# A change to a kernel

A Trainium2 kernel in Tile. Each change is traced through the code before it is run; then its result is given, and at the end why.

## The inputs

From the reference program:

~~~python
D_MODEL = 1024
BATCH = 1
SEQ = 256
DEPTH = 1
SSM_GROUP = 16
N_SSM_GROUPS = 32
SSM_WIDTH = SSM_GROUP * N_SSM_GROUPS
SSM_STATE = 64
DT_MIN = 0.001
DT_MAX = 0.1
N_HEADS = 8
HEAD_DIM = 64
ATTN_WIDTH = N_HEADS * HEAD_DIM
MOBA_BLOCK = 256
MOBA_TOPK = 3
Q_CHUNK = 128
ROPE_THETA = 10000.0
D_FF = 2816
RMS_EPS = 1e-6
NEG_INF = -1e30
IN_WIDTH = SSM_WIDTH + 3 * ATTN_WIDTH + 2 * D_MODEL
kernel_name = "hybrid_s5_moba_macaron_block"
_drawn_inputs = setup_inputs
def setup_inputs(seed: int = 0) -> dict:
    key = jax.random.key(seed)
    ks = iter(jax.random.split(key, 40))
    def nrm(shape, scale):
        return jax.random.normal(next(ks), shape, jnp.float32) * scale
    def gain(shape):
        return 1.0 + nrm(shape, 0.01)
    G, P, Hg = N_SSM_GROUPS, SSM_STATE, SSM_GROUP
    a_im_base = jnp.pi * jnp.arange(P, dtype=jnp.float32)
    return {
        "x": nrm((BATCH, SEQ, D_MODEL), 1.0),
        "ffn1_norm": gain((DEPTH, D_MODEL)),
        "ffn1_w_gate": nrm((DEPTH, D_MODEL, D_FF), D_MODEL ** -0.5),
        "ffn1_w_up": nrm((DEPTH, D_MODEL, D_FF), D_MODEL ** -0.5),
        "ffn1_w_down": nrm((DEPTH, D_FF, D_MODEL), D_FF ** -0.5),
        "mix_norm": gain((DEPTH, D_MODEL)),
        "w_in": nrm((DEPTH, D_MODEL, IN_WIDTH), D_MODEL ** -0.5),
        "ssm_a_re": -0.5 + nrm((DEPTH, G, P), 0.01),
        "ssm_a_im": a_im_base + nrm((DEPTH, G, P), 0.01),
        "ssm_b_re": nrm((DEPTH, G, P, Hg), (2.0 * Hg) ** -0.5),
        "ssm_b_im": nrm((DEPTH, G, P, Hg), (2.0 * Hg) ** -0.5),
        "ssm_c_re": nrm((DEPTH, G, Hg, P), (2.0 * P) ** -0.5),
        "ssm_c_im": nrm((DEPTH, G, Hg, P), (2.0 * P) ** -0.5),
        "ssm_d": nrm((DEPTH, SSM_WIDTH), 1.0),
        "ssm_log_dt": jax.random.uniform(next(ks), (DEPTH, G), jnp.float32, math.log(DT_MIN), math.log(DT_MAX)),
        "glu_w": nrm((DEPTH, SSM_WIDTH, SSM_WIDTH), SSM_WIDTH ** -0.5),
        "glu_b": nrm((DEPTH, SSM_WIDTH), 0.01),
        "w_branch_ssm": nrm((DEPTH, SSM_WIDTH, D_MODEL), SSM_WIDTH ** -0.5),
        "w_branch_attn": nrm((DEPTH, ATTN_WIDTH, D_MODEL), ATTN_WIDTH ** -0.5),
        "w_out": nrm((DEPTH, D_MODEL, D_MODEL), D_MODEL ** -0.5),
        "ffn2_norm": gain((DEPTH, D_MODEL)),
        "ffn2_w_gate": nrm((DEPTH, D_MODEL, D_FF), D_MODEL ** -0.5),
        "ffn2_w_up": nrm((DEPTH, D_MODEL, D_FF), D_MODEL ** -0.5),
        "ffn2_w_down": nrm((DEPTH, D_FF, D_MODEL), D_FF ** -0.5),
        "final_norm": gain((D_MODEL,)),
    }
def setup_inputs(seed=0):
    import zlib
    import numpy as np
    out = dict(_drawn_inputs(seed))
    spreads = {}
    factors = {'ffn1_norm': 8.0,
     'mix_norm': 8.0,
     'ssm_a_re': 64.0,
     'ssm_a_im': 41.36,
     'ssm_b_re': 60.816,
     'ssm_b_im': 59.384,
     'ssm_c_re': 59.76,
     'ssm_c_im': 59.6,
     'ssm_log_dt': 43.208,
     'glu_b': 200.0,
     'ffn2_norm': 199.436,
     'final_norm': 184.773}
    for name, (base, spread) in spreads.items():
        noise = np.random.default_rng([zlib.crc32(name.encode()), seed]).standard_normal(out[name].shape)
        drawn = base * np.exp(spread * noise) if base else spread * noise
        out[name] = __import__('jax').numpy.asarray(drawn.astype(out[name].dtype))
    for name, factor in factors.items():
        out[name] = (out[name] * factor).astype(out[name].dtype)
    return out
~~~

## The kernel

This version passes the check below.

~~~python
import math
from contextlib import ExitStack
import numpy as np
import concourse.bass as bass
import concourse.tile as tile
from concourse import mybir
from concourse._compat import with_exitstack
F32 = mybir.dt.float32
F32R = mybir.dt.float32r
I32 = mybir.dt.int32
AF = mybir.ActivationFunctionType
ALU = mybir.AluOpType
AX = mybir.AxisListType
PSUM = bass.MemoryType.PSUM
T = 256
D = 1024
KD = D // 128
FF = 2816
KF = FF // 128
SW = 512
NH = 8
HD = 64
NGP = 16
NC = 64
UT = 8
RB = 5
FH1, FH2 = 2, 1
RMS_EPS = 1e-6
NEG = -1e30
MAGIC = 12582912.0
TWO_PI = 2.0 * math.pi
C1 = 6.28125
C2 = math.floor((TWO_PI - C1) * 2.0 ** 18) / 2.0 ** 18
C3 = TWO_PI - C1 - C2
PI_LO = 3.1415925
TURN = 6.283185
EXP_C = [1.9875691500e-4, 1.3981999507e-3, 8.3334519073e-3, 4.1665795894e-2, 1.6666665459e-1, 5.0000001201e-1, 1.0]
RSQRT_MAGIC = float(0x5F1FFFF9)
RSQRT_A = 0.703952253
RSQRT_B = 2.38924456
_COLS = {}
_off = 0
for _n, _w in (("ident", 128), ("mask", 128), ("cos", T), ("sin", T), ("chunk", NC), ("eye32", 32),
               ("glub", 4), ("d", 4), ("are", NGP), ("aim", NGP), ("ldt", NGP)):
    _COLS[_n] = (_off, _off + _w)
    _off += _w
CONST_W = _off
@with_exitstack
def hybrid_layer(ctx: ExitStack, tc: tile.TileContext, xT, wst, consts, bc, out):
    nc = tc.nc
    V, S, G, PE = nc.vector, nc.scalar, nc.gpsimd, nc.tensor
    NU = wst.shape[0]
    cp = ctx.enter_context(tc.tile_pool(name="cp", bufs=1))
    ring = ctx.enter_context(tc.tile_pool(name="ring", bufs=RB))
    stg = ctx.enter_context(tc.tile_pool(name="stg", bufs=4))
    ev = ctx.enter_context(tc.tile_pool(name="ev", bufs=2))
    ps_m = ctx.enter_context(tc.tile_pool(name="ps_m", bufs=3, space=PSUM))
    ps_s = ctx.enter_context(tc.tile_pool(name="ps_s", bufs=2, space=PSUM))
    ps_a = ctx.enter_context(tc.tile_pool(name="ps_a", bufs=3, space=PSUM))
    ctx.enter_context(tc.manual_schedule())
    def tt(out, a, b, op=ALU.mult, eng=None):
        (eng or V).tensor_tensor(out=out, in0=a, in1=b, op=op)
    def ts(out, a, s1, op0, s2=None, op1=None, eng=None):
        if op1 is None:
            (eng or V).tensor_scalar(out=out, in0=a, scalar1=s1, scalar2=None, op0=op0)
        else:
            (eng or V).tensor_scalar(out=out, in0=a, scalar1=s1, scalar2=s2, op0=op0, op1=op1)
    def stt(out, a, s, b, op0, op1):
        V.scalar_tensor_tensor(out=out, in0=a, scalar=s, in1=b, op0=op0, op1=op1)
    def act(out, a, func=AF.Copy, **kw):
        S.activation(out=out, in_=a, func=func, **kw)
    xg = cp.tile([128, 4 * KD + KD * T], F32, name="xg")
    gn = xg[:, 0:4 * KD].rearrange("p (a k) -> p a k", a=4)
    x = xg[:, 4 * KD:].rearrange("p (k t) -> p k t", k=KD)
    cst = cp.tile([128, CONST_W], F32, name="cst")
    def const(n):
        return cst[:, _COLS[n][0]:_COLS[n][1]]
    ident = const("ident")
    ones = cp.tile([128, 128], F32, name="ones")
    V.memset(ones, 1.0)
    warm = cp.tile([128, 1], F32, name="warm")
    act(warm, ones[:, 0:1], AF.Silu)
    halfpi = cp.tile([128, 1], F32, name="halfpi")
    V.memset(halfpi, math.pi / 2)
    inv = cp.tile([128, T], F32, name="inv")
    inv_tm = cp.tile([128, 2], F32, name="inv_tm")
    nrm = cp.tile([128, 2, 2], F32, name="nrm")
    acc = cp.tile([128, T], F32, name="acc")
    staged, split = {}, {}
    state = {"load": 0, "hi": 0, "lo": 0, "back": 0, "at": -1}
    LA = RB - 1
    def cuts(n):
        return [0, 256, 512, 1024] if n == 0 else [0, 512, 1024] if n == 1 else [0, 1024]
    def load(n, i):
        if i == 0:
            staged[n] = stg.tile([128, UT * 128], F32, name="stage", tag="stage")
        c = slice(*cuts(n)[i:i + 2])
        nc.sync.dma_start(out=staged[n][:, c], in_=wst[n, :, c])
    def hi(n, i):
        if i == 0:
            split[n] = [ring.tile([128, UT * 128], F32R, name="wh", tag="wh"), None]
            split.pop(n - RB, None)
        c = slice(*cuts(n)[i:i + 2])
        act(split[n][0][:, c], staged[n][:, c])
    def lo(n, i):
        if i == 0:
            split[n][1] = ring.tile([128, UT * 128], F32R, name="wl", tag="wl")
        c = slice(*cuts(n)[i:i + 2])
        tt(split[n][1][:, c], staged[n][:, c], split[n][0][:, c], ALU.subtract)
    def load_to(u):
        while state["load"] <= min(u, NU - 1):
            load(state["load"], 0)
            state["load"] += 1
    def split_hi(u):
        while state["hi"] <= min(u, NU - 1):
            load_to(state["hi"])
            hi(state["hi"], 0)
            state["hi"] += 1
    def split_lo(u):
        while state["lo"] <= min(u, NU - 1):
            split_hi(state["lo"])
            lo(state["lo"], 0)
            staged.pop(state["lo"])
            state["lo"] += 1
    deferred = []
    hooks = {}
    def weight(n, cnt=1):
        u, s = divmod(n, UT)
        if u > state["at"]:
            state["at"] = u
            split_hi(u + LA - state["back"])
            split_lo(u + LA - 1 - state["back"])
            load_to(u + LA + 2)
            while deferred:
                deferred.pop(0)()
            if u in hooks:
                hooks.pop(u)()
        h, lo = split[u]
        return h[:, s * 128:(s + cnt) * 128], lo[:, s * 128:(s + cnt) * 128]
    pos = [0]
    def mm3(ps, n, xh, xl, start, stop):
        wh, wl = weight(n)
        PE.matmul(ps, wh, xh, start=start, stop=False)
        PE.matmul(ps, wh, xl, start=False, stop=False)
        PE.matmul(ps, wl, xh, start=False, stop=stop)
    def gemm(xh, xl, nk, ps=None):
        if ps is None:
            ps = ps_m.tile([128, T], F32, name="mm", tag="mm")
        for k in range(nk):
            mm3(ps, pos[0] + k, xh[:, k, :], xl[:, k, :], k == 0, k == nk - 1)
        pos[0] += nk
        return ps
    xh = cp.tile([128, KD, T], F32R, name="xh")
    xl = cp.tile([128, KD, T], F32R, name="xl")
    def split_x(k, g):
        act(xh[:, k, :], x[:, k, :], scale=gn[:, g, k:k + 1])
        stt(xl[:, k, :], x[:, k, :], gn[:, g, k:k + 1], xh[:, k, :], ALU.mult, ALU.subtract)
    def square(k, first, last=False):
        dst = acc if first else ev.tile([128, T], F32, name="sq", tag="sq")
        act(dst, x[:, k, :], AF.Square)
        if not first:
            tt(acc, acc, dst, ALU.add, eng=V if last else G)
    def norm(extra=None):
        pss = [ps_a.tile([128, 1], F32, name="nps", tag="at") for _ in range(2)]
        terms = [acc] if extra is None else [acc, extra]
        for n, a in enumerate(terms):
            for i in range(2):
                for o in (0, 64):
                    PE.matmul(pss[i][o:o + 64, :], a[:, i * 128 + o:i * 128 + o + 64], ones[:, 0:1],
                              start=n == 0, stop=n == len(terms) - 1)
        v, t, y = nrm[:, 0, :], nrm[:, 1, :], inv_tm
        for i in range(2):
            ts(v[:, i:i + 1], pss[i], 1.0 / D, ALU.mult, RMS_EPS, ALU.add)
        ts(y.bitcast(I32), v.bitcast(I32), -0.5, ALU.mult, RSQRT_MAGIC, ALU.add)
        tt(t, y, y)
        tt(t, t, v)
        stt(y, t, RSQRT_B, y, ALU.subtract, ALU.mult)
        tt(t, y, y)
        stt(t, t, RSQRT_A * RSQRT_A, v, ALU.mult, ALU.mult)
        ts(v, t, -0.375 * RSQRT_A, ALU.mult, 1.25 * RSQRT_A, ALU.add)
        tt(v, v, t)
        stt(y, v, 1.875 * RSQRT_A, y, ALU.subtract, ALU.mult)
    def spread(copy=True):
        dg = ev.tile([128, 2, 128], F32, name="dg", tag="sq")
        ps = ps_a.tile([128, T], F32, name="ips", tag="at")
        for i in range(2):
            ts(dg[:, i, :], ident, inv_tm[:, i:i + 1], ALU.mult)
        PE.matmul(ps, ones, dg.rearrange("p a b -> p (a b)"), start=True, stop=True)
        act(inv, ps)
        return ps
    def psum(i):
        if i % 2:
            return ps_a.tile([128, T], F32, name="mma", tag="at")
        return ps_m.tile([128, T], F32, name="mm", tag="mm")
    def ffn(pool, bg, parts, norm_at, done):
        kh = KF // parts
        for f in range(parts):
            ah = pool.tile([128, kh, T], F32R, name="ah", tag="ah")
            al = pool.tile([128, kh, T], F32R, name="al", tag="al")
            def finish(j, gs, up):
                tt(gs, gs, up)
                act(ah[:, j, :], gs)
                deferred.append(lambda o=al[:, j, :], a=gs, b=ah[:, j, :]: tt(o, a, b, ALU.subtract))
            def gated(gp):
                gs = ev.tile([128, T], F32, name="gs", tag="gs")
                tt(gs, gp, inv)
                act(gs, gs, AF.Silu)
                return gs
            for j in range(kh):
                if f == 0 and j < 2:
                    if j == 0:
                        first = [psum(i) for i in range(4)]
                        for k in range(KD):
                            for i in range(4):
                                mm3(first[i], pos[0], xh[:, k, :], xl[:, k, :], k == 0, k == KD - 1)
                                pos[0] += 1
                            if k == norm_at:
                                norm()
                        if norm_at is None:
                            norm()
                        spread()
                    gs = gated(first[2 * j])
                    finish(j, gs, first[2 * j + 1])
                else:
                    gs = gated(gemm(xh, xl, KD, psum(0)))
                    finish(j, gs, gemm(xh, xl, KD, psum(1)))
                bg(1.5)
            for m in range(KD):
                ps = gemm(ah, al, kh)
                t = ev.tile([128, T], F32, name="dn", tag="sg")
                stt(t, ps, 0.5, inv, ALU.mult, ALU.mult)
                tt(x[:, m, :], t, x[:, m, :], ALU.add)
                if f == parts - 1:
                    done(m)
                bg(0.8)
    def s5_build(pool, tab):
        bct = pool.tile([128, 4, NGP, 32], F32, name="bct")
        def fetch():
            nc.sync.dma_start(out=cst, in_=consts)
            nc.sync.dma_start(out=bct, in_=bc.rearrange("p (a g n) -> p a g n", a=4, g=NGP))
        hooks[2] = fetch
        br, bi, cr, ci = (bct[:, i] for i in range(4))
        sm = pool.tile([128, 48, NGP], F32, name="sm")
        ki = pool.tile([128, NGP], I32, name="ki")
        names = {}
        def s(n):
            if n not in names:
                names[n] = len(names)
            return sm[:, names[n], :]
        def pts(out, a, s1, op0, s2=None, op1=None):
            ts(out, a, s1, op0, s2, op1, eng=G)
        def ptt(out, a, b, op=ALU.mult):
            tt(out, a, b, op, eng=G)
        def pstt(out, a, s1, b, op0, op1):
            pts(s("tmp"), a, s1, op0)
            ptt(out, s("tmp"), b, op1)
        def exp(dst, src):
            a, b, r, p = s("ea"), s("eb"), s("er"), s("ep")
            pts(a, src, 88.0, ALU.min, -87.0, ALU.max)
            pts(b, a, 1.0 / math.log(2.0), ALU.mult, MAGIC, ALU.add)
            pts(b, b, MAGIC, ALU.subtract)
            pstt(r, b, -0.693359375, a, ALU.mult, ALU.add)
            pstt(r, b, 2.12194440e-4, r, ALU.mult, ALU.add)
            pts(p, r, EXP_C[0], ALU.mult)
            for c in EXP_C[1:]:
                pstt(p, p, c, r, ALU.add, ALU.mult)
            pts(p, p, 1.0, ALU.add)
            pts(ki, b, 127.0, ALU.add, 8388608.0, ALU.mult)
            ptt(dst, p, ki.bitcast(F32))
        def reduce(dst, src, t):
            pts(t, src, 1.0 / TWO_PI, ALU.mult, MAGIC, ALU.add)
            pts(t, t, MAGIC, ALU.subtract)
            pstt(dst, t, -C1, src, ALU.mult, ALU.add)
            pstt(dst, t, -C2, dst, ALU.mult, ALU.add)
            pstt(dst, t, -C3, dst, ALU.mult, ALU.add)
        yield 0.0
        are, aim = const("are"), const("aim")
        dt, y, t = s("dt"), s("y"), s("t")
        exp(dt, const("ldt"))
        ptt(t, aim, dt)
        reduce(y, t, s("k"))
        phi = s("phi")
        pts(t, y, 4.0, ALU.mult)
        reduce(phi, t, s("k"))
        pts(y, y, PI_LO, ALU.min, -PI_LO, ALU.max)
        u, uh, ul = s("u"), s("uh"), s("ul")
        pts(u, phi, 1.0 / TWO_PI, ALU.mult)
        pts(uh, u, 48.0, ALU.add)
        pts(uh, uh, 48.0, ALU.subtract)
        ptt(ul, u, uh, ALU.subtract)
        yk = s("yk")
        ptt(t, are, dt)
        mag = s("mag")
        exp(mag, t)
        den = s("den")
        ptt(den, are, are)
        ptt(t, aim, aim)
        ptt(den, den, t, ALU.add)
        sn, cs = s("sn"), s("cs")
        yield 8.0
        act(yk, y, AF.Abs)
        act(sn, y, AF.Sin)
        act(cs, yk, AF.Sin, scale=-1.0, bias=halfpi)
        m2, m4 = s("m2"), s("m4")
        ptt(m2, mag, mag)
        ptt(m4, m2, m2)
        pr, pi = {}, {}
        for d in range(1, 5):
            pr[d], pi[d] = s(f"pr{d}"), s(f"pi{d}")
        ptt(pr[1], mag, cs)
        ptt(pi[1], mag, sn)
        def cmul(o, a, b):
            ptt(s("q1"), pr[a], pr[b])
            ptt(s("q2"), pi[a], pi[b])
            ptt(s("q3"), pr[a], pi[b])
            ptt(s("q4"), pi[a], pr[b])
            ptt(pr[o], s("q1"), s("q2"), ALU.subtract)
            ptt(pi[o], s("q3"), s("q4"), ALU.add)
        nr, fr, fi = s("nr"), s("fr"), s("fi")
        V.reciprocal(out=den, in_=den)
        pts(nr, pr[1], -1.0, ALU.add)
        ptt(s("q1"), nr, are)
        ptt(s("q2"), pi[1], aim)
        ptt(s("q3"), pi[1], are)
        ptt(s("q4"), nr, aim)
        ptt(s("q1"), s("q1"), s("q2"), ALU.add)
        ptt(s("q3"), s("q3"), s("q4"), ALU.subtract)
        ptt(fr, s("q1"), den)
        ptt(fi, s("q3"), den)
        cmul(2, 1, 1)
        cmul(3, 2, 1)
        cmul(4, 2, 2)
        npr, npi = {}, {}
        for d in range(1, 5):
            npr[d], npi[d] = s(f"npr{d}"), s(f"npi{d}")
            pts(npr[d], pr[d], -1.0, ALU.mult)
            pts(npi[d], pi[d], -1.0, ALU.mult)
        shape = [128, NGP, NC]
        t1 = pool.tile(shape, F32, name="t1", tag="t1")
        t2 = pool.tile(shape, F32, name="t2", tag="t2")
        ch = const("chunk")[:, None, :].to_broadcast(shape)
        C = tab.tile(shape, F32, name="rotc", tag="rotc")
        Sn = tab.tile(shape, F32, name="rots", tag="rots")
        tt(C, uh[:, :, None].to_broadcast(shape), ch)
        yield 1.2
        tt(Sn, ul[:, :, None].to_broadcast(shape), ch)
        yield 1.2
        tt(t1, C, Sn, ALU.add)
        yield 1.2
        ts(t1, t1, MAGIC, ALU.add, MAGIC, ALU.subtract)
        yield 0.7
        tt(t1, C, t1, ALU.subtract)
        yield 1.2
        tt(t1, t1, Sn, ALU.add)
        yield 1.2
        act(t2, t1, AF.Abs)
        act(Sn, t1, AF.Sin, scale=TURN)
        act(C, t2, AF.Sin, scale=-TURN, bias=halfpi)
        M4 = tab.tile(shape, F32, name="m4t", tag="m4t")
        G.tensor_copy(M4, m4[:, :, None].to_broadcast(shape))
        G.memset(M4[:, :, 0:1], 0.0)
        yield 0.1
        w = [128, NGP, 32]
        q1 = pool.tile(w, F32, name="q1", tag="t1")
        q2 = pool.tile(w, F32, name="q2", tag="t2")
        def bcast(a):
            return a[:, :, None].to_broadcast(w)
        def cpair(dst, ar, ai, br_, bi_, op):
            n = ar.shape[1]
            a1, a2 = q1[:, :n], q2[:, :n]
            tt(a1, ar, br_)
            tt(a2, ai, bi_)
            tt(dst, a1, a2, op)
        bbr = pool.tile(w, F32, name="bbr")
        bbi = pool.tile(w, F32, name="bbi")
        cpair(bbr, br, bi, bcast(fr), bcast(fi), ALU.subtract)
        yield 1.9
        cpair(bbi, bi, br, bcast(fr), bcast(fi), ALU.add)
        yield 1.9
        Rt = [tab.tile([128, NGP, 128], F32, name=f"rt{i}", tag=f"rt{i}") for i in range(2)]
        Rp = pool.tile([128, 8, 4, 32], F32, name="rp")
        CA = [tab.tile([128, NGP, 5, 32], F32, name=f"ca{i}") for i in range(2)]
        Tt = tab.tile([128, NGP, 4, 32], F32, name="tt")
        G.memset(Tt, 0.0)
        def fill_r(part, half):
            sl = slice(8 * half, 8 * half + 8)
            w8 = [128, 8, 32]
            def b8(a):
                return a[:, sl, None].to_broadcast(w8)
            for e in range(4):
                o = Rp[:, :, 3 - e, :]
                if e == 0:
                    act(o, (bbr, bbi)[part][:, sl])
                elif part == 0:
                    cpair(o, bbr[:, sl], bbi[:, sl], b8(pr[e]), b8(pi[e]), ALU.subtract)
                else:
                    cpair(o, bbr[:, sl], bbi[:, sl], b8(pi[e]), b8(pr[e]), ALU.add)
                yield 1.0 if e else 0.1
        def turn_r(part, half):
            for b in range(2):
                ps = ps_s.tile([128, 4, 128], F32, name="rps", tag="s5")
                for i in range(4):
                    PE.transpose(ps[:, i, :], Rp[:, 4 * b + i].rearrange("p a b -> p (a b)"), ident)
                g0 = 8 * half + 4 * b
                act(Rt[part][:, g0:g0 + 4, :], ps)
                yield 0.3
        g1 = pool.tile(w, F32, name="g1")
        g2 = pool.tile(w, F32, name="g2")
        def fill_c(part):
            for e in range(5):
                o = CA[part][:, :, e, :]
                if e == 0:
                    ts(o, (cr, ci)[part], 1.0 if part == 0 else -1.0, ALU.mult, eng=G)
                    continue
                ptt(g1, cr, bcast((pr, npi)[part][e]))
                ptt(g2, ci, bcast((pi, npr)[part][e]))
                ptt(o, g1, g2, (ALU.subtract, ALU.add)[part])
        fill_c(0)
        fill_c(1)
        for part in range(2):
            for half in range(2):
                yield from fill_r(part, half)
                yield 2.0
                yield from turn_r(part, half)
        kps = ps_s.tile([128, 4, 128], F32, name="kps", tag="s5")
        for j in range(4):
            for part in range(2):
                for q in range(4):
                    PE.matmul(kps[32 * q:32 * q + 32, j, :], (bbr, bbi)[part][:, 4 * j + q, :],
                              CA[part][:, 4 * j + q, 0:4, :].rearrange("p a b -> p (a b)"),
                              start=part == 0, stop=part == 1)
        yield 1.9
        ed = pool.tile([128, 4, 32], F32, name="ed")
        tt(ed, const("eye32")[:, None, :].to_broadcast([128, 4, 32]),
           const("d")[:, :, None].to_broadcast([128, 4, 32]))
        tt(kps[:, :, 0:32], kps[:, :, 0:32], ed, ALU.add)
        yield 1.9
        Tv = Tt.rearrange("p (j q) t n -> p j q (t n)", q=4)
        for q in range(4):
            for sh in range(4):
                act(Tv[32 * sh:32 * sh + 32, :, q, 32 * sh:128], kps[32 * q:32 * q + 32, :, 0:128 - 32 * sh])
            yield 0.5
        tab_out.update(C=C, S=Sn, M4=M4, Rt=Rt, CA=CA, T=Tt)
    tab_out = {}
    def mixer(pool, tab):
        C, Sn, M4, Rt, CA, Tt = (tab_out[n] for n in ("C", "S", "M4", "Rt", "CA", "T"))
        def token_major(name, side):
            acc2 = [ps_m.tile([128, 512], F32, name=name, tag="mm") for _ in range(2)]
            for k in range(KD):
                wh, wl = weight(pos[0], 4)
                for i in range(2):
                    sl = slice(i * 128, (i + 1) * 128)
                    PE.matmul(acc2[i], xh[:, k, sl], wh, start=k == 0, stop=False)
                    PE.matmul(acc2[i], xh[:, k, sl], wl, start=False, stop=False)
                    PE.matmul(acc2[i], xl[:, k, sl], wh, start=False, stop=k == KD - 1)
                pos[0] += 4
                if k in side:
                    side[k]()
            return acc2
        up = token_major("up", {2: norm})
        spread()
        cosi, sini = const("cos"), const("sin")
        U = pool.tile([128, NGP, 2, 32], F32, name="U")
        for i in range(2):
            us = pool.tile([128, 512], F32, name="us5", tag="us5", bufs=2)
            act(us, up[i], scale=inv_tm[:, i:i + 1])
            V.transpose(out=U[:, :, i, :], in_=us.rearrange("p (g n) -> p g n", g=NGP))
        Uc = U.rearrange("p g i c -> p g (i c)")
        tt(cosi, cosi, inv)
        tt(sini, sini, inv)
        Wr = pool.tile([128, NGP, NC], F32, name="Wr", tag="Wr")
        Wi = pool.tile([128, NGP, NC], F32, name="Wi", tag="Wi")
        W2r, W2i = Wr, Wi
        X = tab.tile([128, 2, NGP, NC], F32, name="X", tag="rt0")
        Xr, Xi = X[:, 0], X[:, 1]
        G.memset(Xr[:, :, 0:1], 0.0)
        G.memset(Xi[:, :, 0:1], 0.0)
        def enter_state(h):
            sl = slice(8 * h, 8 * h + 8)
            bp = [ps_s.tile([128, 8, NC], F32, name="bps", tag="s5") for _ in range(2)]
            for g2 in range(2):
                o = slice(64 * g2, 64 * g2 + 64)
                for gp in range(8):
                    for part in range(2):
                        PE.matmul(bp[part][o, gp, :], Rt[part][:, 8 * h + gp, o], Uc[:, 8 * h + gp, :],
                                  start=True, stop=True)
            t1 = pool.tile([128, 8, NC], F32, name="z1", tag="z1", bufs=2)
            t2 = pool.tile([128, 8, NC], F32, name="z2", tag="z2", bufs=2)
            tt(t1, bp[0], C[:, sl])
            tt(t2, bp[1], Sn[:, sl])
            tt(Wr[:, sl], t1, t2, ALU.add)
            t1 = pool.tile([128, 8, NC], F32, name="z1", tag="z1", bufs=2)
            t2 = pool.tile([128, 8, NC], F32, name="z2", tag="z2", bufs=2)
            tt(t1, bp[1], C[:, sl])
            tt(t2, bp[0], Sn[:, sl])
            tt(Wi[:, sl], t1, t2, ALU.subtract)
        def flat(a):
            return a.rearrange("p g c -> p (g c)")
        def scan(h):
            sl = slice(8 * h, 8 * h + 8)
            for a, b in ((Wr, W2r), (Wi, W2i)):
                V.tensor_tensor_scan(out=flat(b[:, sl]), data0=flat(M4[:, sl]), data1=flat(a[:, sl]), initial=0.0,
                                     op0=ALU.mult, op1=ALU.add)
        def leave_state(h):
            sl = slice(8 * h, 8 * h + 8)
            n = NC - 1
            for dst, a, b, op, eng in ((Xr, W2r, W2i, ALU.subtract, V), (Xi, W2i, W2r, ALU.add, G)):
                t1 = pool.tile([128, 8, NC], F32, name="z1", tag="z1", bufs=2)
                t2 = pool.tile([128, 8, NC], F32, name="z2", tag="z2", bufs=2)
                tt(t1[:, :, 0:n], a[:, sl, 0:n], C[:, sl, 0:n], eng=eng)
                tt(t2[:, :, 0:n], b[:, sl, 0:n], Sn[:, sl, 0:n], eng=eng)
                tt(dst[:, sl, 1:NC], t1[:, :, 0:n], t2[:, :, 0:n], op, eng=eng)
        yt = {}
        def s5_out(j):
            yp = ps_s.tile([128, 4, 4, 32], F32, name="yps", tag="s5")
            ypf = yp.rearrange("p g t n -> p g (t n)")
            for gg in range(4):
                for term in range(3):
                    for par in range(2):
                        gp = 2 * (4 * j + gg) + par
                        if term == 0:
                            l, r = Xr[:, gp, :], CA[0][:, gp, 1:5, :]
                        elif term == 1:
                            l, r = Xi[:, gp, :], CA[1][:, gp, 1:5, :]
                        else:
                            l, r = Uc[:, gp, :], Tt[:, gp]
                        PE.matmul(ypf[64 * par:64 * par + 64, gg, :], l, r.rearrange("p a b -> p (a b)"),
                                  start=term == 0, stop=term == 2)
            yg = pool.tile([128, 4, 4, 32], F32, name="yg", tag="us5", bufs=2)
            act(yg.rearrange("p t g n -> p g t n"), yp, AF.Gelu_apprx_tanh)
            return yg
        def s5_turn(j, yg):
            if j == 0:
                yhl = tab.tile([128, 2, 4, T], F32R, name="yhl", tag="rt1")
                yt["h"], yt["l"] = yhl[:, 0], yhl[:, 1]
                yt["f"] = pool.tile([128, 4, T], F32, name="yf", tag="qks")
            yp = ps_s.tile([128, 4, 2, 2, 32], F32, name="ytp", tag="s5")
            for t in range(4):
                PE.transpose(yp[:, t].rearrange("p a i c -> p (a i c)"), yg[:, t].rearrange("p g n -> p (g n)"), ident)
            sl = slice(2 * j, 2 * j + 2)
            for i in range(2):
                act(yt["f"][:, sl, i * 128:(i + 1) * 128].rearrange("p a (t c) -> p a t c", t=4),
                    yp[:, :, :, i, :].rearrange("p t a c -> p a t c"))
            act(yt["h"][:, sl, :], yt["f"][:, sl, :])
            tt(yt["l"][:, sl, :], yt["f"][:, sl, :], yt["h"][:, sl, :], ALU.subtract)
        raw = {}
        def qk(name):
            raw[name + "s"] = pool.tile([128, 4, T], F32, name=name + "s", tag="qks")
            if name == "q":
                raw["q"] = qz.rearrange("p (m e) t -> p m e t", e=2)[:, :, 0, :]
            else:
                raw["k"] = pool.tile([128, 4, T], F32, name="k", tag="k")
            for m in range(4):
                ps = gemm(xh, xl, KD)
                act(raw[name][:, m, :], ps)
                yield
            for b in range(4):
                o = b ^ 1
                S.dma_start(out=raw[name + "s"][32 * b:32 * b + 32], in_=raw[name][32 * o:32 * o + 32])
            yield
        qz = pool.tile([128, NH, T], F32, name="qz")
        G.memset(qz.rearrange("p (m e) t -> p m e t", e=2)[0:64, :, 1, :], 0.0)
        def rope_q(m):
            t1 = pool.tile([128, T], F32, name="r1", tag="z1", bufs=2)
            t2 = pool.tile([128, T], F32, name="r2", tag="z2", bufs=2)
            tt(t1, raw["q"][:, m, :], cosi)
            tt(t2, raw["qs"][:, m, :], sini, eng=G)
            for e in range(2):
                o = slice(64 * e, 64 * e + 64)
                tt(qz[o, 2 * m + e, :], t1[o], t2[o], ALU.add)
            G.memset(qz[64:128, 2 * m, :], 0.0)
        def rope_k(m):
            t1 = pool.tile([128, T], F32, name="r1", tag="z1", bufs=2)
            t2 = pool.tile([128, T], F32, name="r2", tag="z2", bufs=2)
            tt(t1, raw["k"][:, m, :], cosi)
            tt(t2, raw["ks"][:, m, :], sini, eng=G)
            tt(raw["k"][:, m, :], t1, t2, ALU.add)
        mask = const("mask")
        at = {}
        def scores(h):
            sp = ps_a.tile([128, 3, 128], F32, name="sps", tag="at")
            kt = raw["k"][:, h // 2, :]
            PE.matmul(sp[:, 0, :], qz[:, h, 0:128], kt[:, 0:128], start=True, stop=True)
            PE.matmul(sp[:, 1:3, :].rearrange("p a b -> p (a b)"), qz[:, h, 128:256], kt, start=True, stop=True)
            dg = sp[:, 0:3:2, :]
            tt(dg, dg, mask[:, None, :].to_broadcast([128, 2, 128]), ALU.add)
            mx = ev.tile([128, 2], F32, name="mx", tag="mx")
            V.tensor_reduce(out=mx[:, 0:1], in_=sp[:, 0, :], axis=AX.X, op=ALU.max)
            V.tensor_reduce(out=mx[:, 1:2], in_=sp[:, 1:3, :].rearrange("p a b -> p (a b)"), axis=AX.X, op=ALU.max)
            ts(mx, mx, -0.125, ALU.mult)
            pt = pool.tile([128, 3, 128], F32, name="pt", tag="pt", bufs=3)
            sm = ev.tile([128, 2], F32, name="sme", tag="sme")
            act(pt[:, 0, :], sp[:, 0, :], AF.Exp, scale=0.125, bias=mx[:, 0:1], accum_out=sm[:, 0:1])
            act(pt[:, 1:3, :].rearrange("p a b -> p (a b)"), sp[:, 1:3, :].rearrange("p a b -> p (a b)"), AF.Exp,
                scale=0.125, bias=mx[:, 1:2], accum_out=sm[:, 1:2])
            return pt, sm
        def normalise(pt, sm):
            V.reciprocal(out=sm, in_=sm)
            act(pt[:, 0, :], pt[:, 0, :], scale=sm[:, 0:1])
            act(pt[:, 1:3, :], pt[:, 1:3, :], scale=sm[:, 1:2])
        def turn_p(pt):
            pp = ps_a.tile([128, 3, 128], F32, name="ptp", tag="at")
            for b in range(3):
                PE.transpose(pp[:, b, :], pt[:, b, :], ident)
            pq = pool.tile([128, 3, 128], F32, name="pq", tag="pq", bufs=3)
            act(pq, pp)
            return pq
        def pv(m, pqs):
            op = ps_a.tile([128, T], F32, name="ops", tag="at")
            for e in range(2):
                h = 2 * m + e
                PE.matmul(op[64 * e:64 * e + 64, :], at["v"][:, 0, 64 * h:64 * h + 64],
                          pqs[e][:, 0:2, :].rearrange("p a b -> p (a b)"), start=True, stop=False)
            for e in range(2):
                h = 2 * m + e
                PE.matmul(op[64 * e:64 * e + 64, 128:256], at["v"][:, 1, 64 * h:64 * h + 64],
                          pqs[e][:, 2, :], start=False, stop=True)
            act(at["h"][:, m, :], op)
            tt(at["l"][:, m, :], op, at["h"][:, m, :], ALU.subtract)
        sgb = pool.tile([128, KD, T], F32, name="sgb")
        at["h"] = at["l"] = None
        pend, pqs, ygs = {}, {}, {}
        gq = qk("q")
        gk = qk("k")
        for m in range(3):
            next(gq)
        enter_state(0)
        next(gq)
        next(gq)
        enter_state(1)
        scan(0)
        for m in range(4):
            next(gk)
            rope_q(m)
            if m == 1:
                scan(1)
        next(gk)
        def score(h):
            pend[h] = scores(h)
        def turn(h):
            pqs[h] = turn_p(pend.pop(h)[0])
        def norm_p(h):
            normalise(*pend[h])
        def weigh(m):
            pv(m, [pqs.pop(2 * m), pqs.pop(2 * m + 1)])
        def s5(j):
            ygs[j] = s5_out(j)
        vp = token_major("vp", {1: lambda: rope_k(0), 2: lambda: rope_k(1), 3: lambda: rope_k(2), 4: lambda: rope_k(3),
                                6: lambda: score(0)})
        at["v"] = tab.tile([128, 2, 512], F32, name="vsb", tag="m4t")
        score(1)
        norm_p(0)
        for i in range(2):
            act(at["v"][:, i, :], vp[i], scale=inv_tm[:, i:i + 1])
        leave_state(0)
        leave_state(1)
        at["h"] = tab.tile([128, 4, T], F32R, name="oh", tag="rotc")
        at["l"] = tab.tile([128, 4, T], F32R, name="ol", tag="rots")
        side = {m: [] for m in range(8)}
        for m in range(8):
            if m in (3, 5, 7):
                side[m] += [(weigh, (m - 3) // 2)]
            side[m] += [(turn, m)]
            if m < 6:
                side[m] += [(score, m + 2)]
            if m < 7:
                side[m] += [(norm_p, m + 1)]
        side[4] += [(s5, 0)]
        side[5] += [(s5, 1)]
        side[6] += [(lambda h: s5_turn(h, ygs[h]), 0)]
        side[7] += [(lambda h: s5_turn(h, ygs[h]), 1)]
        for m in range(8):
            ps = gemm(xh, xl, KD)
            tt(sgb[:, m, :], ps, inv)
            for f, h in side[m]:
                f(h)
        zh = pool.tile([128, 4, T], F32R, name="zh", tag="Wr")
        zl = pool.tile([128, 4, T], F32R, name="zl", tag="Wi")
        for m in range(4):
            ps = gemm(yt["h"], yt["l"], 4)
            if m == 0:
                weigh(3)
            for q in (2 * m, 2 * m + 1):
                act(sgb[:, q, :], sgb[:, q, :], AF.Sigmoid)
            sg = ev.tile([128, T], F32, name="sg", tag="sg")
            act(sg, ps, AF.Sigmoid, bias=const("glub")[:, m:m + 1])
            tt(sg, sg, yt["f"][:, m, :])
            act(zh[:, m, :], sg)
            tt(zl[:, m, :], sg, zh[:, m, :], ALU.subtract)
        for m in range(8):
            ps = gemm(at["h"], at["l"], 4)
            tt(sgb[:, m, :], sgb[:, m, :], ps)
        gs = {}
        def gate(m):
            ps = gemm(xh, xl, KD)
            gs[m] = ev.tile([128, T], F32, name="gs", tag="gs")
            tt(gs[m], ps, inv)
            act(gs[m], gs[m], AF.Sigmoid)
        gate(0)
        for m in range(8):
            if m < 7:
                gate(m + 1)
            ps = gemm(zh, zl, 4)
            t = gs.pop(m)
            tt(t, t, ps)
            tt(sgb[:, m, :], t, sgb[:, m, :], ALU.add)
            for q in ([m] if m == 7 else range(7) if m == 6 else []):
                act(xh[:, q, :], sgb[:, q, :])
                tt(xl[:, q, :], sgb[:, q, :], xh[:, q, :], ALU.subtract)
    def load_x(k0, k1):
        c = slice(0 if k0 == 0 else 4 * KD + k0 * T, 4 * KD + k1 * T)
        nc.sync.dma_start(out=xg[:, c], in_=xT[:, c])
    load_x(0, 1)
    load(0, 0)
    load(0, 1)
    load_x(1, 2)
    load(0, 2)
    load_x(2, 4)
    load(1, 0)
    load(1, 1)
    load_x(4, 6)
    load(2, 0)
    load_x(6, 8)
    load(3, 0)
    for k, parts in ((0, ((0, 0), (0, 1))), (1, ((0, 2),)), (2, ((1, 0),)), (3, ((1, 1),)), (4, ()), (5, ((2, 0),)),
                     (6, ()), (7, ((3, 0),))):
        split_x(k, 0)
        for n, i in parts:
            hi(n, i)
            lo(n, i)
        if k >= 4:
            square(k - 4, k == 4, True)
    for k in range(4, KD):
        square(k, False, True)
    state.update(load=4, hi=4, lo=4)
    def idle(n):
        pass
    with tc.tile_pool(name="tab", bufs=1) as tab:
        with tc.tile_pool(name="f1", bufs=1) as f1:
            gen = s5_build(f1, tab)
            next(gen)
            def after_ffn1(m):
                split_x(m, 1)
                square(m, m == 0, m == KD - 1)
            owed = [0.0]
            def bg(budget):
                owed[0] += budget
                while owed[0] > 0:
                    owed[0] -= next(gen, 1e9)
            ffn(f1, bg, FH1, None, after_ffn1)
            for _ in gen:
                pass
        with tc.tile_pool(name="mx", bufs=1) as mxp:
            mixer(mxp, tab)
            for m in range(8):
                ps = gemm(xh, xl, KD)
                tt(x[:, m, :], ps, x[:, m, :], ALU.add)
                square(m, m == 0, m == KD - 1)
    with tc.tile_pool(name="f2", bufs=1) as f2:
        for k in range(KD):
            split_x(k, 2)
        last = ev.tile([128, T], F32, name="last", tag="us")
        def after_ffn2(m):
            if m < KD - 1:
                square(m, m == 0)
            else:
                tt(last, x[:, m, :], x[:, m, :])
            act(x[:, m, :], x[:, m, :], scale=gn[:, 3, m:m + 1])
        ffn(f2, idle, FH2, 4, after_ffn2)
        norm(last)
        ips = spread()
        for k in range(KD):
            tt(x[:, k, :], x[:, k, :], *((inv, ALU.mult, G) if k in (2, 5, 7) else (ips,)))
        for k in range(0, KD, 2):
            nc.sync.dma_start(out=out[:, k:k + 2, :], in_=x[:, k:k + 2, :])
def _perm():
    col = np.arange(T)
    i, r = np.divmod(col, 128)
    s, c = np.divmod(r, 32)
    return i * 128 + 4 * c + s
def _feature_perm():
    f = np.arange(SW)
    ft, r = np.divmod(f, 128)
    j, par = np.divmod(ft, 2)
    gg, n = np.divmod(r, 32)
    gp = 2 * (4 * j + gg) + par
    return gp * 32 + n
def _tiles(w):
    k, n = w.shape
    return w.reshape(k // 128, 128, n // 128, 128).transpose(0, 2, 1, 3)
def kernel(**inputs):
    import concourse.bacc as _bacc
    from concourse.bass_utils import run_bass_kernel_spmd as _run
    a = {n: np.asarray(v) for n, v in inputs.items()}
    perm, fp = _perm(), _feature_perm()
    def cols(w):
        t = _tiles(w)
        return t.transpose(1, 0, 2, 3).reshape(-1, 128, 128)
    def rows(w):
        return _tiles(w).reshape(-1, 128, 128)
    def swiglu_w(n, parts):
        kh = KF // parts
        g, u = _tiles(a[n + "_w_gate"][0]), _tiles(a[n + "_w_up"][0])
        gu = np.stack([g.transpose(1, 0, 2, 3), u.transpose(1, 0, 2, 3)], axis=1)
        dn = a[n + "_w_down"][0]
        seq = []
        for f in range(parts):
            part = gu[f * kh:(f + 1) * kh]
            if f == 0:
                seq.append(part[:2].transpose(2, 0, 1, 3, 4).reshape(-1, 128, 128))
                part = part[2:]
            seq += [part.reshape(-1, 128, 128), cols(dn[f * kh * 128:(f + 1) * kh * 128])]
        return seq
    wi = a["w_in"][0]
    o = np.cumsum([0, SW, NH * HD, NH * HD, NH * HD, D, D])
    wu, wq, wk, wv, wgs, wga = (wi[:, o[i]:o[i + 1]] for i in range(6))
    glu = a["glu_w"][0][fp][:, fp]
    gates = cols(wgs).reshape(KD, KD, 128, 128)
    branch = cols(a["w_branch_ssm"][0][fp]).reshape(KD, 4, 128, 128)
    mixed = [gates[0]]
    for m in range(KD):
        mixed += [gates[m + 1], branch[m]] if m < KD - 1 else [branch[m]]
    stream = swiglu_w("ffn1", FH1) + [
        rows(wu), cols(wq), cols(wk), rows(wv), cols(wga), cols(glu),
        cols(a["w_branch_attn"][0])] + mixed + [cols(a["w_out"][0])] + swiglu_w("ffn2", FH2)
    wst = np.concatenate(stream, axis=0)
    nu = wst.shape[0] // UT
    wst = np.ascontiguousarray(wst.reshape(nu, UT, 128, 128).transpose(0, 2, 1, 3)).reshape(nu, 128, UT * 128)
    xT = a["x"][0][perm].T.reshape(KD, 128, T).transpose(1, 0, 2).reshape(128, -1)
    gains = np.concatenate([a[n].reshape(KD, 128).T for n in ("ffn1_norm", "mix_norm", "ffn2_norm", "final_norm")], axis=1)
    pos = perm.astype(np.float32)
    freq = (np.float32(10000.0) ** (-np.arange(0, HD, 2, dtype=np.float32) / np.float32(HD))).astype(np.float32)
    ang = (pos[None, :] * freq[:, None]).astype(np.float32)
    cos, sin = np.cos(ang), np.sin(ang)
    p128 = perm[:128]
    mask = np.where(p128[None, :] <= p128[:, None], np.float32(0.0), np.float32(NEG))
    def pairs(w):
        return np.broadcast_to(w, (NGP * 2, 64)).reshape(NGP, 128).T
    parts = {
        "ident": np.eye(128), "mask": mask, "cos": np.tile(cos, (4, 1)),
        "sin": np.concatenate([-sin, sin, -sin, sin]), "chunk": np.broadcast_to(np.arange(NC), (128, NC)),
        "eye32": np.tile(np.eye(32), (4, 1)), "glub": a["glu_b"][0][fp].reshape(4, 128).T,
        "d": a["ssm_d"][0].reshape(4, 128).T, "are": pairs(a["ssm_a_re"][0]), "aim": pairs(a["ssm_a_im"][0]),
        "ldt": pairs(a["ssm_log_dt"][0][:, None]),
    }
    consts = np.concatenate([parts[n].astype(np.float32) for n in _COLS], axis=1)
    def padded(w):
        z = np.zeros((NGP, 2, 64, 2, 16), np.float32)
        w = w.reshape(NGP, 2, 64, 16)
        for g in range(2):
            z[:, g, :, g, :] = w[:, g]
        return z.reshape(NGP, 128, 32).transpose(1, 0, 2).reshape(128, -1)
    bc = np.concatenate([padded(a["ssm_b_re"][0]), padded(a["ssm_b_im"][0]),
                         padded(a["ssm_c_re"][0].transpose(0, 2, 1)), padded(a["ssm_c_im"][0].transpose(0, 2, 1))], axis=1)
    host = {"xT": np.concatenate([gains, xT], axis=1), "wst": wst, "consts": consts, "bc": bc}
    nc = _bacc.Bacc("TRN2", target_bir_lowering=False, num_devices=1)
    arrays, args = {}, []
    for n, v in host.items():
        v = np.ascontiguousarray(v, dtype=np.float32)
        arrays[f"in_{n}_dram"] = v
        args.append(nc.dram_tensor(f"in_{n}_dram", v.shape, F32, kind="ExternalInput").ap())
    args.append(nc.dram_tensor("out_0_dram", (128, KD, T), F32, kind="ExternalOutput").ap())
    with tile.TileContext(nc) as tc:
        hybrid_layer(tc, *args)
    r = _run(nc, [arrays], core_ids=[0])
    got = r.results[0]["out_0_dram"]
    y = np.empty((T, D), np.float32)
    y[perm] = got.transpose(2, 1, 0).reshape(T, D)
    return y.reshape(1, T, D)
~~~

## The check

Each version is built for the chip and then run in the instruction-level simulator with its race detector on. The run must end, and the outputs must be finite and agree with the reference within bounds. A version can fail by a data race, a semaphore race, a deadlock, NaN or inf, wrong values, a read of memory that it has not written, or a refusal by the build. The simulator fills memory that was never written with NaN and refuses most reads of bytes that still belong to an earlier tile. Tile gives a tile its slot at its first write; tiles of one tag take their slots in the order in which the code first writes them, while other ready work may be reordered; a deadlock over slots is found when the kernel is built. The race detector takes semaphore waits and drains, with what follows from them, as order. Queue order serves between TensorE's matmuls and transposes, except in the row-tile case below; on another engine it does not order a compute instruction's write after an earlier compute instruction's read, whatever the distance. It also counts as data races, when nothing orders them, two engines on one PSUM bank and 32-partition quadrant, reads included; two matmuls from different row tiles of one tiling mode into one bank and quadrant; and two Pool instructions in which different Q7 cores both read or both write the same 16 partitions, the cores being counted from each operand's start partition. A wait on an engine's compute instruction covers its earlier compute instructions. Most reads of SBUF or PSUM bytes last written under another tensor's name are refused, padding included.

## Change 1, to the kernel above

~~~diff
--- before.py
+++ after.py
@@ -143,11 +143,13 @@
         PE.matmul(ps, wh, xh, start=start, stop=False)
         PE.matmul(ps, wh, xl, start=False, stop=False)
         PE.matmul(ps, wl, xh, start=False, stop=stop)
-    def gemm(xh, xl, nk, ps=None):
+    def gemm(xh, xl, nk, ps=None, side={}):
         if ps is None:
             ps = ps_m.tile([128, T], F32, name="mm", tag="mm")
         for k in range(nk):
             mm3(ps, pos[0] + k, xh[:, k, :], xl[:, k, :], k == 0, k == nk - 1)
+            if k in side:
+                side[k]()
         pos[0] += nk
         return ps
     xh = cp.tile([128, KD, T], F32R, name="xh")
@@ -160,9 +162,13 @@
         act(dst, x[:, k, :], AF.Square)
         if not first:
             tt(acc, acc, dst, ALU.add, eng=V if last else G)
-    def norm(extra=None):
-        pss = [ps_a.tile([128, 1], F32, name="nps", tag="at") for _ in range(2)]
-        terms = [acc] if extra is None else [acc, extra]
+    def norm(extra=None, pool=ps_a, tag="at"):
+        if extra is None:
+            ps = pool.tile([128, 2], F32, name="nps", tag=tag)
+            pss, terms = [ps[:, 0:1], ps[:, 1:2]], [acc]
+        else:
+            pss = [ps_a.tile([128, 1], F32, name="nps", tag="at") for _ in range(2)]
+            terms = [acc, extra]
         for n, a in enumerate(terms):
             for i in range(2):
                 for o in (0, 64):
@@ -180,9 +186,9 @@
         ts(v, t, -0.375 * RSQRT_A, ALU.mult, 1.25 * RSQRT_A, ALU.add)
         tt(v, v, t)
         stt(y, v, 1.875 * RSQRT_A, y, ALU.subtract, ALU.mult)
-    def spread(copy=True):
+    def spread(pool=ps_a, tag="at"):
         dg = ev.tile([128, 2, 128], F32, name="dg", tag="sq")
-        ps = ps_a.tile([128, T], F32, name="ips", tag="at")
+        ps = pool.tile([128, T], F32, name="ips", tag=tag)
         for i in range(2):
             ts(dg[:, i, :], ident, inv_tm[:, i:i + 1], ALU.mult)
         PE.matmul(ps, ones, dg.rearrange("p a b -> p (a b)"), start=True, stop=True)
@@ -202,7 +208,7 @@
                 act(ah[:, j, :], gs)
                 deferred.append(lambda o=al[:, j, :], a=gs, b=ah[:, j, :]: tt(o, a, b, ALU.subtract))
             def gated(gp):
-                gs = ev.tile([128, T], F32, name="gs", tag="gs")
+                gs = ev.tile([128, T], F32, name="gs", tag="gs", bufs=3)
                 tt(gs, gp, inv)
                 act(gs, gs, AF.Silu)
                 return gs
@@ -214,13 +220,21 @@
                             for i in range(4):
                                 mm3(first[i], pos[0], xh[:, k, :], xl[:, k, :], k == 0, k == KD - 1)
                                 pos[0] += 1
-                            if k == norm_at:
-                                norm()
-                        if norm_at is None:
-                            norm()
-                        spread()
+                            if norm_at is not None and k == norm_at:
+                                norm(None, ps_s, "s5")
+                            if norm_at is not None and k == norm_at + 2:
+                                spread(ps_s, "s5")
+                    if norm_at is None:
+                        continue
                     gs = gated(first[2 * j])
                     finish(j, gs, first[2 * j + 1])
+                elif f == 0 and j == 2 and norm_at is None:
+                    gate = gemm(xh, xl, KD, psum(0))
+                    norm(None, ps_s, "s5")
+                    up = gemm(xh, xl, KD, psum(1), {5: lambda: spread(ps_s, "s5")})
+                    first += [gate, up]
+                    for i in range(3):
+                        finish(i, gated(first[2 * i]), first[2 * i + 1])
                 else:
                     gs = gated(gemm(xh, xl, KD, psum(0)))
                     finish(j, gs, gemm(xh, xl, KD, psum(1)))
@@ -458,7 +472,6 @@
                     side[k]()
             return acc2
         up = token_major("up", {2: norm})
-        spread()
         cosi, sini = const("cos"), const("sin")
         U = pool.tile([128, NGP, 2, 32], F32, name="U")
         for i in range(2):
@@ -466,8 +479,6 @@
             act(us, up[i], scale=inv_tm[:, i:i + 1])
             V.transpose(out=U[:, :, i, :], in_=us.rearrange("p (g n) -> p g n", g=NGP))
         Uc = U.rearrange("p g i c -> p g (i c)")
-        tt(cosi, cosi, inv)
-        tt(sini, sini, inv)
         Wr = pool.tile([128, NGP, NC], F32, name="Wr", tag="Wr")
         Wi = pool.tile([128, NGP, NC], F32, name="Wi", tag="Wi")
         W2r, W2i = Wr, Wi
@@ -622,7 +633,11 @@
         pend, pqs, ygs = {}, {}, {}
         gq = qk("q")
         gk = qk("k")
-        for m in range(3):
+        next(gq)
+        spread()
+        tt(cosi, cosi, inv)
+        tt(sini, sini, inv)
+        for m in range(2):
             next(gq)
         enter_state(0)
         next(gq)
@@ -693,7 +708,7 @@
         gs = {}
         def gate(m):
             ps = gemm(xh, xl, KD)
-            gs[m] = ev.tile([128, T], F32, name="gs", tag="gs")
+            gs[m] = ev.tile([128, T], F32, name="gs", tag="gs", bufs=3)
             tt(gs[m], ps, inv)
             act(gs[m], gs[m], AF.Sigmoid)
         gate(0)
@@ -759,7 +774,7 @@
     with tc.tile_pool(name="f2", bufs=1) as f2:
         for k in range(KD):
             split_x(k, 2)
-        last = ev.tile([128, T], F32, name="last", tag="us")
+        last = f2.tile([128, T], F32, name="last")
         def after_ffn2(m):
             if m < KD - 1:
                 square(m, m == 0)
~~~

### Trace

**Step 1. The hunks in order.**
- `gemm` gains `side`, a dictionary of callables run after tile k.
- `norm` without `extra` uses one [128,2] PSUM tile, in a pool and tag given by the caller. With `extra` it keeps two "at" tiles.
- `spread` takes a pool and tag and drops the unused `copy`.
- Tag "gs" in `ev` goes to 3 buffers at both of its tile sites.
- `ffn`: ffn1 (`norm_at` None) holds back gating for j = 0, 1 and does it at j = 2. ffn2 places norm at k = 4 and spread at k = 6, in `ps_s`.
- Mixer: `spread` and the two `inv` products on cos and sin move behind the first `next(gq)`. The q loop shrinks from 3 trips to 2.
- `last` moves from `ev` tag "us" to pool `f2`.

**Step 2. Names and calls.** Are the defaults bound? `pool=ps_a` is evaluated at the `def`, after `ps_a` is created. `{2: norm}` calls with no argument and takes the `extra is None` arm. `norm(last)` passes `extra` and reaches `terms = [acc, extra]`. `norm(None, ps_s, "s5")` and `spread(ps_s, "s5")` match their signatures. The locals `gate` and `up` in `ffn` hide nothing that is used there.

**Step 3. Two columns in one bank.** The matmuls go (i=0,o=0), (i=0,o=64), (i=1,o=0), (i=1,o=64), each writing 64 partitions by 1 column. With one term, start and stop are both true. Does the third one's start damage column 0? The Trainium skill's PSUM page says that `first_mm` clears bits over the bank and quadrants, not data. Column 0 receives no later accumulation, so its number stays. The two-term case, where column 1's start would spoil column 0's second add if they shared a bank, keeps separate tiles in the `else` arm.
All four contract over 128 rows, so different row tiles do not arise. o=0 and o=64 are different quadrants. The VectorE reads `ts(v[:, i:i+1], pss[i], ...)` are traced after all four matmuls. Could the read of column 0 overlap the write of column 1? The dependency tracking is by bank within a tensor, so the read waits for the last matmul too.

**Step 4. PSUM slots in ffn1.** Three "mm" banks, two "s5" and three "at" make eight. `first` takes psum(0..3): mm, at, mm, at. At j = 2, `psum(0)` takes the third mm and `psum(1)` the third at. Six tiles are live, none yet read. Norm takes s5 slot one and spread s5 slot two. Nothing waits for a slot there. Had norm stayed in `ps_a`, it would have competed; it does not. The first drawing on an old slot is the gemm for j = 3, traced after all six reads in `for i in range(3)`. No slot cycle appears.

**Step 5. Can the engines wait in a ring at k = 5 of up?** The TensorE spread matmul waits for VectorE's `dg`. VectorE's queue ahead of it holds the norm chain and the low split of unit 8 (unit 5 + LA − 1 = 8). "wl" has five slots, so unit 8 reuses unit 3's, whose last matmuls precede gate on TensorE. ScalarE's high split of unit 9 needs unit 4's "wh" slot, freed by gate, also earlier. The staged loads for units up to 11 need four stage slots; unit 11 takes unit 7's, whose split is at u = 4. The chain runs forward only.

**Step 6. Weight order.** Host: `part[:2]` is k-major with four tiles per k, 32 tiles, units 0 to 3. Next comes j = 2 gate (tiles 32–39, unit 4), then up (40–47, unit 5). Code: after j = 0, `pos[0]` is 32; j = 1 continues without using weights; gate and up read 32–47. `side[k]()` runs before `pos[0] += nk`, but spread never reads `pos`. Order matches. For ffn2 nothing in the stream changes.

**Step 7. The gs buffers and deferred subtracts.** `finish` for i = 0, 1, 2 makes three gs tiles and three deferred lambdas, flushed on the next new unit. That is unit 6, the first `weight` of j = 3's gate gemm, evaluated before `gated` makes its tile. So three tiles are live at most, exactly 3 slots. With the former two, the third first write would precede the flush that it waits for; with `bufs=3` it has a slot of its own. Lambda defaults bind `al[:, j, :]`, `gs` and `ah` per call. From j = 3 to 10 one entry is flushed per unit. At the down projection, pos = 176 = 22·8, a new unit, so al column 10 is written before its read.

**Step 8. Who writes `inv` and `ident` before their readers?** `ident` comes with the hook at u = 2, inside the first loop; spread in ffn1 is at unit 5. `inv` is written by `act(inv, ps)` inside up's k = 5, and `gated` follows the gemm. In ffn2, spread at k = 6 comes before `gated(first[0])`; between k = 4 and 6 nobody reads `inv`. `dg` uses "sq", whose last readers are the startup adds.

**Step 9. Background generator.** Two `bg(1.5)` calls vanish, 3 units of budget. Unfinished parts are drained by `for _ in gen: pass`. Its "s5" tiles begin far behind the nps and ips reads. In ffn1 `xh` is rewritten only in `after_ffn1`.

**Step 10. Mixer.** In the stretch between norm and the moved spread, readers use `inv_tm` (`act(us, up[i], scale=inv_tm...)`), not `inv`. The first `next(gq)` does m = 0 of q and copies it raw. cos and sin are scaled once, before `rope_q(0)`. Trips: 1 + 2, then two more, total five: four gemms and the DMA stage, as before. One `at` slot for nps and one for ips fit. The two up banks are read by ScalarE, and q's first gemm takes the third mm.

**Step 11. Space and `last`.** `ev` loses tag "us" (2 × 1 KiB) and gains 1 KiB for gs: net −1 KiB. `f2` gains 1 KiB beside ah and al of 22 KiB each, while tab and mx are closed. `last` is first written by `tt(last, x, x)` at m = 7 and read by `norm(last)` inside the `with`, so the pool is still open. Operands are fp32 SBUF, legal for VectorE and as a stationary.

**Step 12. Forecast.** No fault remains. The riskiest new access is column 0 of the shared nps bank after column 1's start. It is closed by `pss, terms = [ps[:, 0:1], ps[:, 1:2]], [acc]`, a single term that never accumulates. Next is the third gs tile, closed by `bufs=3`. The version should build and give the same numbers.

Verdict before the run: it passes the check (chance of passing: 92 in 100).

### Result

The version passed the check.

## Why change 1 passed

A near version deadlocked:

~~~text
DeadlockException: Deadlock detected!
Tile gs_370 (needed by I-371, InstTensorTensor from kernel.py::62) is waiting for a slot of tag 'gs' (without tag= or offset=, a tile's tag is its name) of pool 'ev' (bufs=2); all of that tag's slots are held by gs_360, gs_365.
Tile stage_486 (needed by I-487, InstDMACopy from kernel.py::98) is waiting for a slot of tag 'stage' (without tag= or offset=, a tile's tag is its name) of pool 'stg' (bufs=4); all of that tag's slots are held by stage_249, stage_281, stage_328, stage_378.
If the tiles on a line above must be live at the same time, raise bufs= for their tag or give some of them another tag.
  line 876, in kernel: with tile.TileContext(nc) as tc:
~~~

From that version to this one (the hunks that bear on the fault; 5 others are left out):

~~~diff
--- before.py
+++ after.py
@@ -207,5 +209,5 @@
                 deferred.append(lambda o=al[:, j, :], a=gs, b=ah[:, j, :]: tt(o, a, b, ALU.subtract))
             def gated(gp):
-                gs = ev.tile([128, T], F32, name="gs", tag="gs")
+                gs = ev.tile([128, T], F32, name="gs", tag="gs", bufs=3)
                 tt(gs, gp, inv)
                 act(gs, gs, AF.Silu)
@@ -219,21 +221,21 @@
                                 mm3(first[i], pos[0], xh[:, k, :], xl[:, k, :], k == 0, k == KD - 1)
                                 pos[0] += 1
-                            if k == norm_at:
-                                norm()
+                            if norm_at is not None and k == norm_at:
+                                norm(None, ps_s, "s5")
                             if norm_at is not None and k == norm_at + 2:
-                                spread()
-                        if norm_at is None:
-                            norm()
+                                spread(ps_s, "s5")
                     if norm_at is None:
                         continue
                     gs = gated(first[2 * j])
                     finish(j, gs, first[2 * j + 1])
+                elif f == 0 and j == 2 and norm_at is None:
+                    gate = gemm(xh, xl, KD, psum(0))
+                    norm(None, ps_s, "s5")
+                    up = gemm(xh, xl, KD, psum(1), {5: lambda: spread(ps_s, "s5")})
+                    first += [gate, up]
+                    for i in range(3):
+                        finish(i, gated(first[2 * i]), first[2 * i + 1])
                 else:
-                    gate = gemm(xh, xl, KD, psum(0))
-                    if f == 0 and j == 2 and norm_at is None:
-                        spread()
-                        for i in range(2):
-                            finish(i, gated(first[2 * i]), first[2 * i + 1])
-                    gs = gated(gate)
+                    gs = gated(gemm(xh, xl, KD, psum(0)))
                     finish(j, gs, gemm(xh, xl, KD, psum(1)))
                 bg(1.5)
~~~

The tightest place is tag "gs" at j = 2 of ffn1. The loop `finish(i, gated(first[2 * i]), first[2 * i + 1])` first-writes three gs tiles. The last read of each is the subtract that `finish` puts into `deferred`. Those subtracts are emitted only when `weight` enters a new unit, here unit 6 (tile 48), in the gate gemm of j = 3. So three tiles must be live together, and `bufs=3` gives each a slot. The flush then comes before the fourth tile's first write.

The near version kept two slots. It finished i = 0 and 1, then ran `gs = gated(gate)` before the up gemm, whose first `weight` call would have flushed. Its message fits: gs_370, needed by an InstTensorTensor (likely `tt(gs, gp, inv)`), waits while gs_360 and gs_365 hold both slots. The stage line is likely a consequence: later weight splits sit behind the stuck instruction, so no stage slot is freed. The deciding rule comes from the message and the code: a slot is freed only after its tile's last reader, and that reader was written later than the waiting write on the same engine, VectorE, whose order `tc.manual_schedule()` fixes as written. Moving all three finishes behind the up gemm would not have helped with two slots (not run), since that gemm's flush comes before they are queued.

On a chip. No chip run of this version is shown, and a pass in the simulator leaves that open.

The trace in hindsight. Step 7 decided it: three gs tiles before the unit 6 flush, hence exactly three slots, and two would have stuck, as the near run shows. One sentence there is false: "From j = 3 to 10 one entry is flushed per unit". Each j spans two units, gate and up. The gate unit of j = 3 flushes three entries, each later gate unit flushes one, and the up units flush none. The conclusion is unaffected, since unit 22 still flushes column 10. The other recounted figures hold: 32 and 176 tiles, units 4 and 5, splits to 9 and 8, loads to 11, five `next(gq)` calls. Step 8's remark that the last "sq" readers are the startup adds holds for ffn1 only; before ffn2's spread they are the adds of `square` after the output projection, which also come earlier, so nothing changes. Step 12 ranked the shared nps bank above gs; the near version, whose `norm` body is not printed, was refused on gs when it was built, which says nothing about that bank. The result settles the slot doubts in steps 4, 5 and 7.

To carry over. When a change batches uses of a tile whose last reader sits in a deferred list, count the tiles first-written before the next flush and compare that count with the tag's `bufs`.
